# A change to a kernel

A Trainium2 kernel in Tile. Each change is traced through the code before it is run; then its result is given, and at the end why.

## The inputs

From the reference program:

~~~python
D_MODEL = 1024
BATCH = 1
SEQ = 512
DEPTH = 2
GRID_W = 64
HEAD_DIM = 64
A_HEADS = 8
A_KV_HEADS = 2
B_HEADS = 8
B_KV_HEADS = 2
C_HEADS = D_MODEL // HEAD_DIM
Q_BLOCK = 128
WINDOW = 128
NA_KH = 8
NA_KW = 16
MEM_TOKENS = 256
MEM_HEADS = 4
MEM_HEAD_DIM = D_MODEL // MEM_HEADS
D_FF = 256 * ((8 * D_MODEL // 3 + 255) // 256)
ROPE_THETA = 10000.0
LN_EPS = 1e-5
RMS_EPS = 1e-6
ALPHA = (2.0 * DEPTH) ** 0.25
BETA = (8.0 * DEPTH) ** -0.25
N_EVEN = (DEPTH + 1) // 2
N_ODD = DEPTH // 2
A_Q = A_HEADS * HEAD_DIM
A_KV = A_KV_HEADS * HEAD_DIM
B_Q = B_HEADS * HEAD_DIM
B_KV = B_KV_HEADS * HEAD_DIM
AB_IN = A_Q + 2 * A_KV + B_Q + 2 * B_KV
AB_OUT = (A_HEADS + B_HEADS) * HEAD_DIM
AB_SPLITS = [A_Q, A_Q + A_KV, A_Q + 2 * A_KV, A_Q + 2 * A_KV + B_Q, A_Q + 2 * A_KV + B_Q + B_KV]
C_WIDTH = C_HEADS * HEAD_DIM
kernel_name = "hybrid_axial_window_neighbourhood_encoder"
_drawn_inputs = setup_inputs
def setup_inputs(seed: int = 0) -> dict:
    key = jax.random.key(seed)
    ks = jax.random.split(key, 20)
    nrm = jax.random.normal
    f32 = jnp.float32
    d_sc = D_MODEL ** -0.5
    return {
        "x": nrm(ks[0], (BATCH, SEQ, D_MODEL), f32),
        "mem": nrm(ks[1], (BATCH, MEM_TOKENS, D_MODEL), f32),
        "ln_g": 1.0 + 0.02 * nrm(ks[2], (DEPTH, 4, D_MODEL), f32),
        "ln_b": 0.02 * nrm(ks[3], (DEPTH, 4, D_MODEL), f32),
        "ffn_w_gate": nrm(ks[4], (DEPTH, 2, D_MODEL, D_FF), f32) * d_sc,
        "ffn_w_up": nrm(ks[5], (DEPTH, 2, D_MODEL, D_FF), f32) * d_sc,
        "ffn_w_down": nrm(ks[6], (DEPTH, 2, D_FF, D_MODEL), f32) * (D_FF ** -0.5) * BETA,
        "ab_w_in": nrm(ks[7], (N_EVEN, D_MODEL, AB_IN), f32) * d_sc,
        "ab_w_out": nrm(ks[8], (N_EVEN, AB_OUT, D_MODEL), f32) * (AB_OUT ** -0.5) * BETA,
        "ab_q_gain": 1.0 + 0.02 * nrm(ks[9], (N_EVEN, HEAD_DIM), f32),
        "ab_k_gain": 1.0 + 0.02 * nrm(ks[10], (N_EVEN, HEAD_DIM), f32),
        "ab_sink": 0.5 * nrm(ks[11], (N_EVEN, B_HEADS), f32),
        "c_w_in": nrm(ks[12], (N_ODD, D_MODEL, 3 * C_WIDTH), f32) * d_sc,
        "c_w_out": nrm(ks[13], (N_ODD, C_WIDTH, D_MODEL), f32) * (C_WIDTH ** -0.5) * BETA,
        "c_rpb": 0.1 * nrm(ks[14], (N_ODD, C_HEADS, 2 * NA_KH - 1, 2 * NA_KW - 1), f32),
        "mem_w_q": nrm(ks[15], (DEPTH, D_MODEL, D_MODEL), f32) * d_sc,
        "mem_w_kv": nrm(ks[16], (DEPTH, D_MODEL, 2 * D_MODEL), f32) * d_sc,
        "mem_w_o": nrm(ks[17], (DEPTH, D_MODEL, D_MODEL), f32) * d_sc * BETA,
    }
def setup_inputs(seed=0):
    import zlib
    import numpy as np
    out = dict(_drawn_inputs(seed))
    spreads = {}
    factors = {'ab_q_gain': 8.0, 'ab_k_gain': 8.0, 'ab_sink': 8.0, 'c_rpb': 8.0}
    for name, (base, spread) in spreads.items():
        noise = np.random.default_rng([zlib.crc32(name.encode()), seed]).standard_normal(out[name].shape)
        drawn = base * np.exp(spread * noise) if base else spread * noise
        out[name] = __import__('jax').numpy.asarray(drawn.astype(out[name].dtype))
    for name, factor in factors.items():
        out[name] = (out[name] * factor).astype(out[name].dtype)
    return out
~~~

## The kernel

This version passes the check below. Parts that the changes do not touch are left out, as marked.

~~~python
import heapq
import math
from contextlib import ExitStack
import numpy as np
import concourse.bass as bass
import concourse.tile as tile
from concourse import mybir
from concourse._compat import with_exitstack
from concourse.masks import make_identity
F32 = mybir.dt.float32
F32R = mybir.dt.float32r
BF16 = mybir.dt.bfloat16
I32 = mybir.dt.int32
AF = mybir.ActivationFunctionType
ALU = mybir.AluOpType
AX = mybir.AxisListType
P = 128
ADDED = (2, 4)
D = 1024
S = 512
NT = S // P
KB = D // P
DFF = 2816
MEM = 256
GRID_W = 64
ROWS = S // GRID_W
ALPHA = 4.0 ** 0.25
LN_EPS = 1e-5
RMS_EPS = 1e-6
BIG = 1e30
C_BLOCKS = [(0, 24, 0), (8, 32, 1), (24, 32, 1), (40, 24, 2)]
BIAS_W = 32
BIAS_L, BIAS_R = 8, 8
class Op:
    __slots__ = ("engine", "ns", "call", "deps", "users", "wait", "ready", "end", "frees", "index", "rank", "dma")
class Space:
    def __init__(self, bufs):
        self.free = [0.0] * bufs
        self.queue = []
        self.next = 0
class Recorder:
    def __init__(self, graph, name):
        self.graph, self.name = graph, name
    def __getattr__(self, method):
        return lambda *args, **kw: self.graph.record(self.name, method, args, kw)
class Graph:
    LATENCY = {"tensor": 55.0, "vector": 36.0, "scalar": 36.0, "gpsimd": 85.0, "sync": 60.0}
    PATIENT = ("vector", "scalar")
    ENGINES = ("tensor", "vector", "scalar", "gpsimd", "sync")
    def __init__(self, tc):
        self.tc, self.nc = tc, tc.nc
        self.ops, self.spaces, self.tiles = [], {}, {}
        for e in self.ENGINES:
            setattr(self, e, Recorder(self, e))
        self.banks, self.after = None, None
    def tile(self, pool, shape, dtype, tag, name, bufs):
        space = self.spaces.setdefault(tag, Space(bufs))
        t = pool.tile(shape, dtype, tag=tag, name=name, bufs=bufs)
        key = t[:].tensor.name
        info = {"space": space, "users": set(), "log": [], "bank": pool is self.banks}
        self.tiles[key] = info
        space.queue.append(info)
        return t
    @staticmethod
    def extent(ap):
        dims = [list(d) for d in ap.ap]
        step = abs(dims[0][0]) or 1
        p0, lo = divmod(ap.offset, step)
        inner = [d for d in dims[1:] if d[1] > 1 and d[0] != 0]
        lo += sum(d[0] * (d[1] - 1) for d in inner if d[0] < 0)
        inner = sorted((abs(d[0]), d[1]) for d in inner)
        size = 1
        while inner and inner[0][0] <= size:
            size += inner[0][0] * (inner[0][1] - 1)
            inner.pop(0)
        runs = [lo]
        for stride, n in inner:
            runs = [r + stride * i for r in runs for i in range(n)]
        if len(runs) > 16:
            runs, size = [min(runs)], max(runs) + size - min(runs)
        return p0, p0 + dims[0][1], tuple((r, r + size) for r in sorted(runs))
    @staticmethod
    def cost(engine, method, out, ins, kw):
        n = 1
        for d in (out if method != "tensor_reduce" else ins[0]).ap[1:]:
            n *= d[1]
        wide = any(z.space == bass.MemoryType.PSUM for z in ins + [out]) if engine != "sync" else False
        if method == "dma_start":
            return max(n * out.ap[0][1] * 4 / 300.0, 600.0) if engine == "sync" else 600.0
        if engine == "tensor":
            return max((n + 32) / 2.4, 110)
        small = sum(1 for z in ins if z.ap[-1][1] == 1 and n > 1)
        if engine == "vector":
            if method in ("tensor_copy", "tensor_scalar") and not wide:
                n = n / 2
            return n / 0.96 + 152 + 60 * (small > 0) + 83 * ("accum_out" in kw)
        if engine == "scalar":
            return n / 1.2 + (165 if wide else 195) + 95 * small + 190 * ("accum_out" in kw)
        return n * {"tensor_scalar": 2.85, "memset": 0.9}.get(method, 2.2) + {"memset": 60}.get(method, 180)
    def record(self, engine, method, args, kw):
        kw = dict(kw)
        aps = [z for z in list(args) + list(kw.values()) if hasattr(z, "tensor")]
        outs = [kw[k] for k in ("out", "accum_out") if k in kw]
        if "out" not in kw:
            outs.insert(0, args[0])
# ... lines 106 to 113 left out
        if self.after and engine in self.after[1]:
            op.deps.add(self.after[0])
        for z, writes in [(z, False) for z in ins] + [(z, True) for z in outs]:
            info = self.tiles.get(z.tensor.name)
            if info is None:
                continue
            p0, p1, runs = self.extent(z)
            opens = writes and kw.get("start", False)
            keep = []
            for q, w, a0, a1, other in info["log"]:
# ... lines 124 to 135 left out
    def emit(self):
# ... lines 137 to 148 left out
        def release(op, t):
            op.ready = max(op.ready, t)
            op.wait -= 1
            if op.wait == 0:
                heapq.heappush(heaps[op.engine], (op.ready, op.rank, op.index, op))
        def grant(space):
            while space.next < len(space.queue) and space.free:
                info = space.queue[space.next]
                space.next += 1
                if info["users"]:
                    t = heapq.heappop(space.free)
                    for op in info["users"]:
                        release(op, t)
        def arrive(e):
            while heaps[e] and heaps[e][0][0] <= now[e]:
                _, rank, i, op = heapq.heappop(heaps[e])
                heapq.heappush(ready[e], (rank, i, op))
# ... lines 166 to 172 left out
        while done < len(self.ops):
# ... lines 174 to 199 left out
            now[e] = t + op.ns
            late = {"sync": 2600.0, "tensor": 165.0}.get(e, 5000.0 if op.dma else 0.0)
            end = now[e] + late
            done += 1
            for u in op.users:
                release(u, now[e] if e == u.engine and not op.dma else end + self.LATENCY[u.engine])
            touched = set()
            for info in op.frees:
                info["left"] -= 1
                info["at"] = max(info.get("at", 0.0), end)
                if info["left"] == 0:
                    heapq.heappush(info["space"].free, info["at"] + 60.0)
                    touched.add(info["space"])
            for space in touched:
                grant(space)
class Kernel:
    def __init__(self, ctx, tc, a, out):
        self.tc, self.a, self.out = tc, a, out
        self.nc = Graph(tc)
        pool = lambda name, bufs, **kw: ctx.enter_context(tc.tile_pool(name=name, bufs=bufs, **kw))
        self.cst = pool("cst", 1)
        self.big = pool("big", 1)
        self.t2p = pool("t2p", 1)
        self.slp = pool("slp", 1)
        self.sm = pool("sm", 8)
        self.psp = self.nc.banks = pool("psp", 8, space=bass.MemoryType.PSUM)
        self.dram = pool("dram", 1, space=bass.MemoryType.DRAM)
        self.n = 0
        self.keep = False
    def name(self, s):
        self.n += 1
        return f"{s}_{self.n}"
    BUFS = {"t2": 14, "slab": 31, "a": 3, "d": 2, "t": 3}
    def tile(self, pool, shape, dt, tag, bufs=None):
        return self.nc.tile(pool, shape, dt, tag, self.name(tag), bufs or self.BUFS.get(tag, 1))
    def t2(self, dt=F32R, shape=(P, 512)):
        return self.tile(self.t2p, list(shape), dt, "t2")
    def slab(self, dt=F32R, shape=(P, 1024)):
        return self.tile(self.slp, list(shape), dt, "slab")
    def pair(self):
        z = self.slab(F32R, (P, 2, 512))
        return z[:, 0, :], z[:, 1, :]
    def ps(self, tag):
        return self.tile(self.psp, [P, 512], F32, tag)
    def small(self, n, tag, bufs=8):
        return self.tile(self.sm, [P, n], F32, tag, bufs)
    def split(self, src, hi, lo, scale=None):
        nc = self.nc
        if scale is None:
            nc.scalar.copy(hi, src)
            nc.vector.tensor_tensor(out=lo, in0=src, in1=hi.bitcast(F32), op=ALU.subtract)
        else:
            nc.scalar.activation(hi, src, AF.Copy, scale=scale)
            nc.vector.scalar_tensor_tensor(
                out=lo, in0=src, scalar=scale, in1=hi.bitcast(F32), op0=ALU.mult, op1=ALU.subtract
            )
    def mm3(self, ps, st, mv, first, last, **kw):
        mm = self.nc.tensor.matmul
        mm(ps, st[0], mv[0], start=first, stop=False, **kw)
        mm(ps, st[0], mv[1], start=False, stop=False, **kw)
        mm(ps, st[1], mv[0], start=False, stop=last, **kw)
    def wide(self, raw, shape, added=False):
        nc = self.nc
        hi, lo = self.slab(F32R, (P, *shape)), self.slab(F32R, (P, *shape))
        nc.scalar.copy(hi, raw)
        if added:
            nc.scalar.activation(lo, raw, AF.Copy, scale=-1.0)
            nc.gpsimd.dma_start(out=lo, in_=raw, accum_op=ALU.add)
        else:
            nc.vector.tensor_tensor(out=lo, in0=raw, in1=hi.bitcast(F32), op=ALU.subtract)
        return hi, lo
    def weights(self, srcs, shape, added=False):
        raw = self.slab(F32, (P, *shape))
        for part, src in srcs:
            self.nc.sync.dma_start(out=part(raw), in_=src)
        return self.wide(raw, shape, added)
    def w_block(self, w, r0, nr, c0, nc_, added=False):
        src = w[r0 : r0 + nr * P, c0 : c0 + nc_].rearrange("(k p) f -> p k f", p=P)
        return self.weights([(lambda r: r, src)], (nr, nc_), added)
    def w_cols(self, w, c0, added=False):
        return [self.w_block(w, 512 * i, 4, c0, 256, added) for i in range(2)]
    def w_cols512(self, w, c0, added=False):
        return [self.w_block(w, 256 * i, 2, c0, 512, added) for i in range(4)]
    def w_rows(self, w, r0, c0=None, added=False):
        if c0 is not None:
            hi, lo = self.w_block(w, r0, 2, c0, 512, added)
            return [(hi[:, b], lo[:, b]) for b in range(2)]
        got = [self.w_block(w, r0 + P * b, 1, 0, D, added) for b in range(2)]
        return [(hi[:, 0], lo[:, 0]) for hi, lo in got]
    def w_rows_pairs(self, w, r0, c0=None, added=False):
        def block(b, n, cols):
            srcs = []
            for s in range(2):
                r = r0 + 256 * s + 64 * b
                srcs.append(
                    (lambda z, s=s: z[64 * s : 64 * s + 64], w[r : r + 64 * n, cols].rearrange("(b p) f -> p b f", p=64))
                )
            return self.weights(srcs, (n, cols.stop - cols.start), added)
        if c0 is None:
            return [(hi[:, 0], lo[:, 0]) for hi, lo in (block(b, 1, slice(0, D)) for b in range(2))]
        return block(0, 2, slice(c0, c0 + 512))
    def rsqrt(self, sums, n, tag, mean, eps):
        nc = self.nc
        y = self.small(n, tag + "y")
        nc.vector.tensor_scalar(y, sums, mean, eps, ALU.mult, ALU.add)
        nc.gpsimd.tensor_tensor(out=y, in0=y, in1=self.nhalf[:, :n], op=ALU.pow)
        return y
    def to_features(self, t):
# ... lines 308 to 310 left out
        for q in range(2):
# ... lines 312 to 317 left out
            if self.keep:
                if t % 2 == 0:
                    self.quarters[q, t // 2] = self.slab(F32, (P, 4, 256))
                nc.scalar.copy(self.quarters[q, t // 2][:, :, (t % 2) * P : (t % 2) * P + P], ps.rearrange("p (k n) -> p k n", k=4))
    def mix(self, dst, x, y, op, engine="vector"):
        getattr(self.nc, engine).tensor_tensor(out=dst, in0=x, in1=y, op=op)
        return dst
    def mixed_features(self):
        b, quarter = self.quarters, lambda: self.slab(F32, (P, 4, 256))
        t1 = self.mix(quarter(), b[0, 1], b[0, 0], ALU.subtract)
        t2 = self.mix(quarter(), b[1, 1], t1, ALU.subtract)
        part = lambda k, n: [z[:, 4 * k : 4 * k + 4, 256 * n : 256 * n + 256] for z in (self.xh, self.xl)]
        self.right = {1: part(0, 0), 2: part(1, 0), 3: part(1, 1)}
        self.right[6] = self.wide(t2, (4, 256))
        self.right[5] = self.wide(t1, (4, 256))
        t3 = self.mix(b[0, 1], b[1, 1], b[0, 1], ALU.subtract)
        self.right[7] = self.wide(t3, (4, 256))
        t4 = self.mix(b[1, 0], b[1, 0], t2, ALU.subtract)
        self.right[4] = part(0, 1)
        self.split(t4, *self.right[4])
    def xT(self, k, lo, hi):
        return self.xh[:, k, lo:hi], self.xl[:, k, lo:hi]
    def load_ln(self, i):
        got = []
        for name in ("ln_g", "ln_b"):
            z = self.slab(F32)
            self.nc.gpsimd.dma_start(out=z, in_=self.a[name][i : i + 1, :].broadcast_to([P, D]))
            got.append(z)
        return got
    def layer_norm(self, t, st, gb):
        nc = self.nc
        g, b = gb
        x = self.x[t]
        nmu = self.small(1, "nmu")
        nc.vector.tensor_scalar(nmu, st[:, 0:1], st[:, 1:2], -1.0 / D, ALU.add, ALU.mult)
        var = self.small(1, "var")
        nc.scalar.activation(self.junk, x, AF.Square, bias=nmu, scale=1.0, accum_out=var)
        y = self.slab(F32)
        nc.vector.scalar_tensor_tensor(out=y, in0=x, scalar=nmu, in1=g, op0=ALU.add, op1=ALU.mult)
        r = self.rsqrt(var, 1, "ln", 1.0 / D, LN_EPS / ALPHA**2)
        nc.vector.scalar_tensor_tensor(out=x, in0=y, scalar=r, in1=b, op0=ALU.mult, op1=ALU.add)
    def down_bank(self, acts, wts, t, h, coef, tag="d"):
        ps = self.ps(tag)
        for i, (act, w) in enumerate(zip(acts, wts)):
            self.mm3(ps, [z[:, t * P : (t + 1) * P] for z in act], w, i == 0, i == len(acts) - 1)
        v = self.x[t][:, h * 512 : (h + 1) * 512]
        self.nc.vector.scalar_tensor_tensor(out=v, in0=ps, scalar=coef, in1=v, op0=ALU.mult, op1=ALU.add)
    def down(self, acts, wts, coef, ln=None):
        nc = self.nc
        n = len(acts)
        for t in range(NT):
            st = self.small(2, "st") if ln else None
            for h in range(2):
                ps = self.ps("d")
                for i in range(n):
                    a = [z[:, t * P : (t + 1) * P] for z in acts[i]]
                    w = [z[:, h * 512 : (h + 1) * 512] for z in wts[i]]
                    self.mm3(ps, a, w, i == 0, i == n - 1)
                v = self.x[t][:, h * 512 : (h + 1) * 512]
                acc = {"accum_out": st[:, h : h + 1]} if ln else {}
                nc.vector.scalar_tensor_tensor(out=v, in0=ps, scalar=coef, in1=v, op0=ALU.mult, op1=ALU.add, **acc)
            if ln:
                self.layer_norm(t, st, ln["gb"])
                self.keep = ln["keep"]
                if ln["last"]:
                    dst = self.out.rearrange("(r c) d -> c r d", c=GRID_W)[16 * t : 16 * t + 16]
                    nc.sync.dma_start(out=dst, in_=self.x[t])
                else:
                    self.to_features(t)
    def project(self, w, b, ps, lo, hi):
        for k in range(KB):
            st = [z[:, k % 4, b * P : (b + 1) * P] for z in w[k // 4]]
            self.mm3(ps[:, lo:hi], st, self.xT(k, lo, hi), k == 0, k == KB - 1)
    def gated(self, pg, pu, n=512, dst=None):
        nc = self.nc
        sg = self.t2(F32)
        nc.scalar.activation(sg[:, :n], pg, AF.Silu)
        if dst is None:
            nc.vector.tensor_tensor(out=sg[:, :n], in0=pu, in1=sg[:, :n], op=ALU.mult)
        else:
            halves = lambda z: z[:, :n].rearrange("p (s n) -> p s n", s=2)
            nc.vector.tensor_tensor(out=dst, in0=halves(pu), in1=halves(sg), op=ALU.mult)
        return sg
# ... lines 401 to 429 left out
    def hidden(self, wg, wu, c0, dst):
        nc = self.nc
        w = {}
        for name, z, r in (("11", wg, 0), ("21", wu, 0), ("22", wu, 512), ("12", wg, 512)):
            w[name] = self.slab(F32, (P, 4, 256))
            nc.sync.dma_start(out=w[name], in_=z[r : r + 512, c0 : c0 + 256].rearrange("(k p) f -> p k f", p=P))
        shape, new = (4, 256), lambda: self.slab(F32, (P, 4, 256))
        left = {1: self.wide(w["11"], shape, 1 in ADDED)}
        s1 = self.mix(new(), w["21"], w["22"], ALU.add)
        left[2] = self.wide(w["12"], shape, 2 in ADDED)
        s2 = self.mix(new(), s1, w["11"], ALU.subtract)
        left[6] = self.wide(s2, shape, 6 in ADDED)
        left[5] = self.wide(s1, shape, 5 in ADDED)
        s3 = self.mix(w["21"], w["11"], w["21"], ALU.subtract)
        left[7] = self.wide(s3, shape, 7 in ADDED)
        s4 = self.mix(s2, w["12"], s2, ALU.subtract)
        left[3] = self.wide(s4, shape, 3 in ADDED)
        left[4] = self.wide(w["22"], shape, 4 in ADDED)
        def product(m, ps, first):
            for b in range(2):
                for k in range(4):
                    st = [z[:, k, b * P : (b + 1) * P] for z in left[m]]
                    mv = [z[:, k, :] for z in self.right[m]]
                    self.mm3(ps[:, b * 256 : b * 256 + 256], st, mv, first and b == k == 0, k == 3, skip_group_check=True)
        pa, pb, pc = self.ps("a"), self.ps("a"), self.ps("a")
        v, u, y = (self.t2(F32) for _ in range(3))
        flat = lambda z: z.rearrange("p b n -> p (b n)")
        product(1, pa, True)
# ... lines 458 to 474 left out
    def split_pair(self, z):
        hi, lo = self.pair()
        if len(z.shape) == 3:
            self.split(z, *(y.rearrange("p (s n) -> p s n", s=z.shape[1]) for y in (hi, lo)))
        else:
            self.split(z, hi, lo)
        return hi, lo
    def down_fast(self, h1, h2, w, r1, r2, coef, u2):
# ... lines 483 to 486 left out
        def mix(dst, x, y, op):
            nc.vector.tensor_tensor(out=dst, in0=x, in1=y, op=op)
            return dst
        bs = {}
        for name, r, c in (("11", r1, 0), ("12", r1, 512), ("22", r2, 512), ("21", r2, 0)):
            z = self.slab(F32, (P, 2, 512))
            nc.sync.dma_start(out=z, in_=w[r : r + 256, c : c + 512].rearrange("(b p) f -> p b f", p=P))
            bs[name] = z
        wide = lambda z: self.wide(z, (2, 512))
        left, right = {}, {}
        left[1] = self.split_pair(a11)
        right[1] = wide(bs["11"])
        t1 = mix(self.slab(F32, (P, 2, 512)), bs["12"], bs["11"], ALU.subtract)
        t2 = mix(self.slab(F32, (P, 2, 512)), bs["22"], t1, ALU.subtract)
        t3 = mix(bs["12"], bs["22"], bs["12"], ALU.subtract)
        s1 = mix(self.t2(F32), a21, a22, ALU.add)
        s2 = mix(self.t2(F32), s1, a11, ALU.subtract)
        left[6], right[6] = self.split_pair(s2), wide(t2)
        hh, hl = wide(h2.rearrange("p s b n -> p s (b n)"))
        left[2], left[4] = (hh[:, 0], hl[:, 0]), (hh[:, 1], hl[:, 1])
        right[2] = wide(bs["21"])
        t4 = mix(bs["21"], bs["21"], t2, ALU.subtract)
        left[5], right[5] = self.split_pair(s1), wide(t1)
        s3 = mix(self.t2(F32), a11, a21, ALU.subtract)
        left[7], right[7] = self.split_pair(s3), wide(t3)
        s4 = mix(self.t2(F32), a12, s2, ALU.subtract)
        left[3], right[3] = self.split_pair(s4), wide(bs["22"])
        right[4] = wide(t4)
# ... lines 515 to 517 left out
        if first:
            u2 = self.slab(F32, (P, 2, 512))
        into = {
            1: lambda b: u2[:, b], 6: lambda b: u2[:, b], 2: lambda b: x[b][:, n1], 5: lambda b: x[2 + b][:, n2],
# ... lines 522 to 524 left out
        for m, tag in ((1, "d"), (6, "t"), (2, 1), (5, "t"), (7, "d"), (3, 5), (4, 7)):
            for b in range(2):
# ... lines 527 to 533 left out
                if m == 1 and first:
                    nc.scalar.activation(v, ps, AF.Copy, scale=coef)
                else:
                    nc.vector.scalar_tensor_tensor(out=v, in0=ps, scalar=coef, in1=v, op0=ALU.mult, op1=ALU.add)
        return u2
    def ffn(self, i, ln_i, last, aside=None):
        nc = self.nc
        wg, wu, wd = (self.a[n][i] for n in ("ffn_w_gate", "ffn_w_up", "ffn_w_down"))
        coef, u2 = 0.5 / ALPHA, None
        for g in range(4):
            h1, h2 = (self.slab(F32, (P, 2, 2, 256)) for _ in range(2))
            if g == 0:
                self.ffn_by_tokens(wg, wu, i == 0, h1)
                self.mixed_features()
            else:
                self.hidden(wg, wu, 256 * g, h1)
            self.hidden(wg, wu, 1024 + 256 * g, h2)
            u2 = self.down_fast(h1, h2, wd, 256 * g, 1024 + 256 * g, coef, u2)
            if g == 0 and aside:
                nc.after = [op for op in nc.ops if op.dma][-1], {"sync"}
                aside()
                nc.after = None
        for t, h in ((0, 1), (2, 0), (2, 1), (1, 1), (3, 0), (3, 1)):
            v = self.x[t][:, h * 512 : (h + 1) * 512]
            nc.gpsimd.tensor_tensor(out=v, in0=v, in1=u2[:, t % 2], op=ALU.add)
        acts, ws = [], []
        for g in range(8, 11):
            both = self.hidden(wg, wu, 256 * g, self.slab(F32, (P, 2, 2, 256)))
            acts += [self.split_pair(both[:, :, b]) for b in range(2)]
            if g == 9:
                continue
            rows = [8] if g == 8 else [9, 10]
            gb = self.load_ln(ln_i) if g == 10 else None
            ws = [z for r in rows for z in self.w_rows(wd, 256 * r)]
            self.down(acts, ws, coef, {"gb": gb, "last": last, "keep": i == 1} if g == 10 else None)
            acts = []
    def transposed(self, parts):
        ps = self.ps("t")
        for lo, n, src in parts:
            self.nc.tensor.transpose(ps[:, lo : lo + n], src, self.ident[:n, :n])
        return ps
    def split_t2(self, ps, lo=0, hi=512, scale=None):
        h, l = self.pair()
        self.split(ps[:, lo:hi], h[:, lo:hi], l[:, lo:hi], scale)
        return h, l
    def normalise(self, u, r, on_vector):
        if on_vector and u.shape[1] > 256:
            return self.nc.vector.tensor_scalar(u, u, r, None, ALU.mult)
        engine = self.nc.vector if on_vector else self.nc.gpsimd
        engine.tensor_tensor(out=u, in0=u, in1=r.broadcast_to(list(u.shape)), op=ALU.mult)
    def softmax(self, u, rows, mn, lo, n, sums=None, on_vector=False):
        nc = self.nc
        l = self.small(1, "l")
        nc.scalar.activation(u[:rows, :n], sums if sums is not None else u[:rows, :n], AF.Exp, bias=mn[:rows], scale=-1.0, accum_out=l[:rows])
        nc.vector.reciprocal(l[:rows], l[:rows])
        self.normalise(u[:rows, lo:n], l[:rows], on_vector)
    def rope(self, src, n_heads, tab, t, dst):
# ... lines 591 to 593 left out
        c = cs[:, 0:1, :].broadcast_to([P, n_heads, 64])
        tmp = self.t2(F32)
        sv = src.rearrange("p (h d) -> p h d", d=64)
        tv = tmp[:, :w].rearrange("p (h d) -> p h d", d=64)
        for half in range(2):
# ... lines 599 to 601 left out
            )
        m = self.t2(F32)
        mv = m[:, :w].rearrange("p (h d) -> p h d", d=64)
        nc.vector.tensor_tensor(out=mv, in0=sv, in1=c, op=ALU.mult)
# ... lines 606 to 608 left out
    def rms(self, ps, n_heads):
        nc = self.nc
        w = n_heads * 64
        sq = self.t2(F32)
        nc.scalar.activation(sq[:, :w], ps, AF.Square)
        sums = self.small(8, "rh")[:, :n_heads]
        nc.vector.tensor_reduce(out=sums, in_=sq[:, :w].rearrange("p (h d) -> p h d", d=64), axis=AX.X, op=ALU.add)
        r = self.rsqrt(sums, n_heads, f"rms{n_heads}", 1.0 / 64, RMS_EPS)
# ... lines 617 to 623 left out
    def padded(self):
        tiles = [self.slab(F32R, (P, NT, 2, P)) for _ in range(2)]
        for z in tiles:
            self.nc.gpsimd.memset(z.bitcast(F32), 0.0)
        return tiles
    def mixer_ab(self, ln_i, last):
        nc, a = self.nc, self.a
        w_in, w_out = a["ab_w_in"], a["ab_w_out"]
        room = []
        def halves():
            if not room:
                z = self.slab(F32, (P, 2, 512))
                room.extend([z[:, 0, :], z[:, 1, :]])
            return room.pop(0)
        nc.after = [op for op in nc.ops if op.engine == "sync"][-1], {"sync"}
        tabs = {}
        for name, gain in (("q", "ab_q_gain"), ("k", "ab_k_gain"), ("b", None)):
            tab = halves()
            tab = tab.rearrange("p (t d) -> p t d", t=NT)
            src = a["rope_1d"] if gain is None else a["rope_2d"]
            for t in range(NT):
                nc.sync.dma_start(out=tab[:, t, :], in_=src.rearrange("(r c) d -> c r d", c=GRID_W)[16 * t : 16 * t + 16])
            if gain:
                gn = self.small(128, "gain", 1)
                nc.sync.dma_start(out=gn[:, 0:64], in_=a[gain][0:1, :].broadcast_to([P, 64]))
                for h in range(2):
                    nc.sync.dma_start(
                        out=gn[:, 64 + 32 * h : 96 + 32 * h],
                        in_=a[gain][0:1, 32 - 32 * h : 64 - 32 * h].broadcast_to([P, 32]),
                    )
                for t in range(NT):
                    nc.gpsimd.tensor_tensor(out=tab[:, t, :], in0=tab[:, t, :], in1=gn, op=ALU.mult)
            tabs[name] = tab
        nsink = self.small(8, "nsink", 1)
        nc.sync.dma_start(out=nsink, in_=a["ab_sink"][0:1, :].broadcast_to([P, 8]))
        nc.vector.tensor_scalar(nsink, nsink, -1.0, None, ALU.mult)
        nc.after = None
        def proj(ps, t, w, ks=range(KB)):
            for k in ks:
                st = self.xT(k, t * P, (t + 1) * P)
                mv = [z[:, k % 2, :] for z in w[k // 2]]
                self.mm3(ps, st, mv, k == 0, k == KB - 1)
            return ps
        def pairs(z, s=None):
            v = z.rearrange("p (pr s d) -> p s pr d", s=2, d=64)
            return v if s is None else v[:, s]
        def value(src, vp, t, n=1):
            dst = []
            for z in vp:
                v = z[:, t].rearrange("p v c -> p (v c)")
                dst.append(bass.AP(v.tensor, v.offset, [list(v.ap[0]), [256, n], [192, 2], [1, 64]]))
            self.split(src.rearrange("p (t v c) -> p t v c", t=n, v=2), *dst)
        def by_rows(z, natural):
            return z.rearrange("p (c r) -> p r c", r=ROWS) if natural else z
        def queries(tiles, pr, natural):
            ps = self.transposed([(t * P, P, tiles[t][:, pr * P : (pr + 1) * P]) for t in range(NT)])
            both = self.pair()
            for s, z in enumerate(both):
                own, other = slice(64 * s, 64 * s + 64), slice(64 - 64 * s, 128 - 64 * s)
                shape = lambda y: y.rearrange("p (r c) -> p r c", r=ROWS) if natural else y
                src = by_rows(ps[own], natural)
                nc.scalar.activation(shape(z[own]), src, AF.Copy, scale=-0.125)
                nc.vector.scalar_tensor_tensor(
                    out=shape(z[other]), in0=src, scalar=-0.125, in1=shape(z[own].bitcast(F32)), op0=ALU.mult, op1=ALU.subtract
                )
            return both
        def keys(tile_, natural):
            got = []
            for s in range(2):
                ps = self.transposed([(t * P, P, tile_[:, t, s].rearrange("p c d -> p (c d)")) for t in range(NT)])
                both = self.pair()
                shape = lambda y: y.rearrange("p (r c) -> p r c", r=ROWS) if natural else y
                self.split(by_rows(ps, natural), *(shape(z) for z in both))
                got.append(both)
            return got
        w0, w1 = self.w_cols512(w_in, 0), self.w_cols512(w_in, 512)
        qa, qb, va = [halves() for _ in range(NT)], [halves() for _ in range(NT)], self.padded()
        ka, kb = (self.slab(F32, (P, NT, 2, 2, 64)) for _ in range(2))
        for cg, t in ((0, 0), (0, 1), (0, 2), (1, 0), (0, 3), (1, 1), (1, 2), (1, 3)):
            ps = proj(self.ps("a"), t, w1 if cg else w0)
# ... lines 704 to 710 left out
        def scores(q, k, t, lo, n):
            ps = self.ps("a")
            for i in range(2):
                nc.tensor.matmul(ps[:, :n], q[:, t * P : (t + 1) * P], k[i][:, lo : lo + n], start=i == 0, stop=i == 1)
            return ps
        def weights_a(pr, s):
            if s == 0:
                q[0] = queries(qa, pr, False)
            p = {}
            for t in range(NT):
                ps = scores(q[0][s], kA[s], t, 0, S)
                mn = self.small(1, "mn")
                nc.vector.tensor_reduce(out=mn, in_=ps, axis=AX.X, op=ALU.min)
                u = self.t2(F32)
                self.softmax(u, P, mn, 0, S, sums=ps, on_vector=t == 0)
                for kk in range(NT):
                    p[t, kk] = u[:, kk * P : (kk + 1) * P]
            return p
        def weights_b(pr, s):
            if s == 0:
                q[0] = queries(qb, pr, True)
            p = {}
            for t in range(NT):
                b0, b1 = max(t - 1, 0), min(t + 2, NT)
                n = (b1 - b0) * P
                ps = scores(q[0][s], kB[s], t, b0 * P, n)
                u = self.t2(F32)
                head = nsink[:, s * 4 + pr : s * 4 + pr + 1]
                nc.gpsimd.tensor_copy(u[:, 0:1], head)
                mn = self.small(1, "mn")
                m0 = (b0 - t + 1) * P
                nc.vector.tensor_tensor_reduce(
                    out=u[:, 1 : 1 + n], in0=ps[:, :n], in1=self.band[:, m0 : m0 + n], scale=1.0, scalar=head,
                    op0=ALU.add, op1=ALU.min, accum_out=mn,
                )
                self.softmax(u, P, mn, 1, 1 + n)
                for kk in range(b0, b1):
                    p[t, kk] = u[:, 1 + (kk - b0) * P : 1 + (kk - b0 + 1) * P]
            return p
        def turned(p):
            got = []
            for kk in range(NT):
                ts = [t for t in range(NT) if (t, kk) in p]
                pt = self.transposed([(t * P, P, p[t, kk]) for t in ts])
                lo, hi = ts[0] * P, (ts[-1] + 1) * P
                got.append((lo, hi, [z[:, lo:hi] for z in self.split_t2(pt, lo, hi)]))
            return got
        def attend(po, s, pts, vp):
            for kk, (lo, hi, pt) in enumerate(pts):
                v = [z[:, kk, s, :] for z in vp]
                self.mm3(po[:, lo:hi], v, pt, s == 0 and kk == 0, s == 1 and kk == NT - 1, skip_group_check=True)
        w2 = self.w_cols512(w_in, 1024)
        vt, vt_, qb_ = self.t2(F32), [], {}
        def last_columns(t, half):
            if half == 0:
                qb_[t] = self.ps("d")
            ps = proj(qb_[t], t, w2, range(4 * half, 4 * half + 4))
            if half == 1:
                self.rope(ps[:, 0:256], 4, tabs["b"], t, pairs(qb[t], 1))
                self.rope(ps[:, 256:384], 2, tabs["b"], t, kb[:, t])
                nc.scalar.copy(vt[:, t * P : (t + 1) * P], ps[:, 384:512])
        def values_turned():
            ps = self.transposed([(t * P, P, vt[:, t * P : (t + 1) * P]) for t in range(NT)])
            vt_.append(self.t2(F32))
            nc.scalar.copy(vt_[0].rearrange("p (r c) -> p r c", r=ROWS), by_rows(ps, True))
        def values_b():
            value(self.transposed([(t * P, P, vt_[0][:, t * P : (t + 1) * P]) for t in range(NT)]), vb, 0, NT)
        def share(h, t):
            self.down_bank(acts[:4], [[z[:, b] for z in wa[h][b0]] for b0 in range(2) for b in range(2)], t, h, 1.0 / ALPHA)
        def half_rows(h):
            wa[h] = [self.w_rows_pairs(w_out, 128 * b, 512 * h) for b in range(2)]
# ... lines 782 to 797 left out
        for n, (f, v, pr, s) in enumerate(heads):
# ... lines 799 to 804 left out
            if s == 1:
                if n < 8:
                    acts.append(self.split_t2(po))
                else:
# ... lines 809 to 812 left out
                    acts.append((h, l))
            for g in aside.get(n, []):
                g()
        gb = self.load_ln(ln_i)
        ws = [z for b in range(2) for z in self.w_rows_pairs(w_out, 512 + 128 * b)]
        self.down(acts[4:], ws, 1.0 / ALPHA, {"gb": gb, "last": last, "keep": False})
    def bias_tables(self):
        g = self.a["rpb_g"]
        row = ROWS * (BIAS_L + BIAS_R + 31)
        self.bias = []
        for head in range(16):
            z = self.tile(self.dram, [P, BIAS_W * ROWS], F32, f"bias{head}")
            src = bass.AP(g.tensor, g.offset + head * ROWS * row + 15 * ROWS, [[row, ROWS], [-ROWS, 16], [1, BIAS_W * ROWS]])
            self.nc.sync.dma_start(out=z.rearrange("(c r) f -> r c f", r=ROWS), in_=src)
            self.bias.append(z)
    def mixer_c(self, ln_i, last):
        nc, a = self.nc, self.a
        w_in, w_out = a["c_w_in"], a["c_w_out"]
        ends = [self.slab(F32R, (P, KB, P)) for _ in range(2)]
        def values(grp, t):
            if t == 0:
                wv[0] = self.w_cols(w_in, 2 * D + 256 * grp)
                vp[grp] = [self.slab(F32R, (P, 2, 4, 2, 64)) for _ in range(2)]
                if grp == 0:
                    for dst, lo in ((slice(64, 128), 0), (slice(0, 64), 448)):
# ... lines 838 to 846 left out
        def queries(pair, first=False):
# ... lines 848 to 850 left out
            for lo, hi in [(0, 128), (128, 256), (256, 512)] if first else [(0, 512)]:
                self.project(wq[0], pair % 2, ps, lo, hi)
            parts = self.t2(), self.t2()
            self.split(ps, *parts, scale=-0.125)
            qs[pair] = self.pair()
            for s, z in enumerate(qs[pair]):
                for i, part in enumerate(parts):
                    nc.sync.dma_start(
                        out=z[64 * i : 64 * i + 64].bitcast(F32), in_=part[64 * s : 64 * s + 64].bitcast(F32)
                    )
        def keys(pair, first=False):
# ... lines 862 to 864 left out
            for lo, hi in [(0, 256), (256, 512)] if first else [(0, 512)]:
                self.project(wk[0], pair % 2, ps, lo, hi)
            parts = self.t2(), self.t2()
            self.split(ps, *parts)
            ks[pair] = [self.pair() for _ in range(2)]
            for s, both in enumerate(ks[pair]):
                for z, part in zip(both, parts):
                    for i in range(2):
                        nc.sync.dma_start(
                        out=z[64 * i : 64 * i + 64].bitcast(F32), in_=part[64 * s : 64 * s + 64].bitcast(F32)
                    )
        def biases(pair):
            table, inner = self.t2(F32), self.t2(F32)
            got = []
            for s in range(2):
                tab = table[:, s * 256 : s * 256 + 256]
                nc.gpsimd.dma_start(out=tab, in_=self.bias[2 * pair + s])
                outer = self.t2(F32)
                dst = [outer[:, 0:192], inner[:, s * 256 : s * 256 + 256], outer[:, 192:384]]
                for i, off in enumerate((64, 0, 0)):
# ... lines 885 to 893 left out
        def weights_of(pair):
            got = []
            for q, k, table in zip(qs.pop(pair), ks.pop(pair), biases(pair)):
                both = [self.t2(F32), self.t2(F32)]
                nc.gpsimd.memset(both[0][:, 0:64], 0.0)
                nc.gpsimd.memset(both[1][:, 448:512], 0.0)
                l = self.small(4, "l4")
                us = []
                for t, (kc, w, kind) in enumerate(C_BLOCKS):
# ... lines 903 to 921 left out
        def turned(us):
            pts = []
            for u in us:
                part = lambda t, j: u[t][:, j * P : (j + 1) * P]
                banks = [
                    [part(0, 1), part(1, 0), part(1, 1), part(2, 0)],
                    [part(2, 1), part(3, 0), part(0, 0), part(3, 1)],
                ]
                got = [self.split_t2(self.transposed([(i * P, P, z) for i, z in enumerate(bank)])) for bank in banks]
                pts.append(got)
            return pts
        def attend(pts, pair):
            pos = [self.ps("d") for _ in range(2)]
            for s, po in enumerate(pos):
                for j in range(4):
                    dst = po[:, j * P : j * P + 256] if j < 3 else po.rearrange("p (c n) -> p c n", c=4)[:, 0:4:3]
                    v = vp[pair // 2][j // 2][:, j % 2, 2 * (pair % 2) + s].rearrange("p z c -> p (z c)")
                    for i, z in enumerate(pts[s][j // 2]):
# ... lines 940 to 943 left out
                        )
            o = self.t2(F32)
            for s, po in enumerate(pos):
                y = o[64 * s : 64 * s + 64]
# ... lines 948 to 950 left out
        def share(n):
            h, t = divmod(n, 4)
            if t == 0:
                wo[h] = [z for r in range(2) for z in self.w_rows(w_out, 256 * r, 512 * h)]
            self.down_bank(acts[:4], wo[h], t, h, 1.0 / ALPHA, "a")
# ... lines 956 to 986 left out
    def memory_turned(self):
        raw = [self.slab(F32) for _ in range(2)]
        for m, z in enumerate(raw):
            self.nc.sync.dma_start(out=z, in_=self.a["mem"][m * P : (m + 1) * P])
        self.mt = []
        for kk in range(4):
            ps = self.transposed(
                [(j * 256 + m * P, P, raw[m][:, (2 * kk + j) * P : (2 * kk + j + 1) * P]) for j in range(2) for m in range(2)]
            )
            self.mt.append(self.split_t2(ps))
    def memory(self, i, ln_i, last):
# ... lines 998 to 1000 left out
        memT = lambda k, lo, hi: [z[:, (k % 2) * 256 + lo : (k % 2) * 256 + hi] for z in mt[k // 2]]
        def project(head):
            wk, wv = self.w_cols(w_kv, 256 * head), self.w_cols(w_kv, D + 256 * head)
            ps = self.ps("a")
            for b in range(2):
# ... lines 1006 to 1016 left out
            v = self.split_t2(ps)
            wq = self.w_cols(w_q, 256 * head)
            q = []
            for b in range(2):
                ps = self.ps("a")
                for lo, hi in [(0, 256), (256, 512)] if head == 0 else [(0, 512)]:
                    self.project(wq, b, ps, lo, hi)
                q.append(self.split_t2(ps, scale=-1.0 / 16))
            return kt, v, q
        def weights_of(kt, q):
            p = []
            for tt in range(2):
                ps = self.ps("a")
                for j in range(2):
                    t = 2 * tt + j
                    for b in range(2):
# ... lines 1033 to 1038 left out
                        )
                mn = self.small(2, "mn2")
                nc.vector.tensor_reduce(out=mn, in_=ps.rearrange("p (j m) -> p j m", j=2), axis=AX.X, op=ALU.min)
                u = self.t2(F32)
                for j in range(2):
                    c = slice(j * 256, j * 256 + 256)
# ... lines 1045 to 1050 left out
                pt = self.transposed(
                    [(t * P, P, p[t // 2][:, (t % 2) * 256 + kb * P : (t % 2) * 256 + (kb + 1) * P]) for t in range(NT)]
                )
                pts.append(self.split_t2(pt))
            got = []
            for db in range(2):
                po = self.ps("d")
                for kb in range(2):
                    c = kb * 256 + db * P
                    self.mm3(po, [z[:, c : c + P] for z in v], pts[kb], kb == 0, kb == 1)
                got.append(self.split_t2(po))
            return got
        acts = []
        kt, v, q = project(0)
        for head in range(4):
            p, now = weights_of(kt, q), v
            if head < 3:
                kt, v, q = project(head + 1)
            else:
                self.down(acts[:4], self.w_rows(w_o, 0) + self.w_rows(w_o, 256), 1.0 / ALPHA)
            acts += attend(p, now)
        gb = self.load_ln(ln_i)
        self.down(acts[4:], self.w_rows(w_o, 512) + self.w_rows(w_o, 768), 1.0 / ALPHA, {"gb": gb, "last": last, "keep": True})
    def load_x(self, t):
        src = self.a["x"].rearrange("(r c) d -> c r d", c=GRID_W)[16 * t : 16 * t + 16]
        self.nc.sync.dma_start(out=self.x[t], in_=src)
    def masks(self):
        self.band = self.tile(self.cst, [P, 384], F32, "band")
        self.nc.sync.dma_start(out=self.band, in_=self.a["band"])
        self.near = self.tile(self.cst, [P, 3, 32], F32, "near")
        self.nc.sync.dma_start(out=self.near, in_=self.a["near"])
    def run(self, phases=8):
        nc, a = self.nc, self.a
        self.ident = self.tile(self.cst, [P, P], F32, "ident")
        make_identity(self.tc.nc, self.ident)
        self.xh = self.tile(self.big, [P, KB, S], F32R, "xh")
        self.xl = self.tile(self.big, [P, KB, S], F32R, "xl")
        self.x = []
        for t in range(NT):
            self.x.append(self.tile(self.big, [P, D], F32, f"x{t}"))
        self.nhalf = self.tile(self.cst, [P, 8], F32, "nhalf")
        nc.gpsimd.memset(self.nhalf, -0.5)
        self.junk = self.tile(self.cst, [P, D], BF16, "junk")
        steps = [
            lambda last: self.ffn(0, 0, last, self.masks),
            lambda last: self.mixer_ab(1, last),
            lambda last: self.memory(0, 2, last),
            lambda last: self.ffn(1, 3, last, self.bias_tables),
            lambda last: self.ffn(2, 4, last),
            lambda last: self.mixer_c(5, last),
            lambda last: self.memory(1, 6, last),
            lambda last: self.ffn(3, 7, last),
        ]
        for i in range(phases):
            steps[i](i == phases - 1)
        nc.emit()
@with_exitstack
def tile_encoder(ctx: ExitStack, tc: tile.TileContext, a: dict, out: bass.AP, phases=8):
    Kernel(ctx, tc, a, out).run(phases)
def _rope(pos, dim):
    inv = np.float32(10000.0) ** (-np.arange(0, dim, 2, dtype=np.float32) / np.float32(dim))
    return pos[:, None] * inv[None, :]
def _table(ang):
    c, s = np.cos(ang.astype(np.float64)), np.sin(ang.astype(np.float64))
    return np.concatenate([c, c, -s, s], axis=1).astype(np.float32)
def _constants():
    n = np.arange(S)
    row, col = (n // GRID_W).astype(np.float32), (n % GRID_W).astype(np.float32)
    two = np.concatenate([_rope(row, 32), _rope(col, 32)], axis=1)
    q, k = np.arange(P)[:, None], np.arange(384)[None, :] - P
    band = np.where(np.abs(k - q) <= 128, 0.0, BIG).astype(np.float32)
    near = np.full((P, 3, 32), BIG, np.float32)
    for i, (qc, kc) in enumerate([(0, 0), (16, 8), (48, 40)]):
# ... lines 1124 to 1126 left out
        near[:, i, :] = np.where((key >= start[:, None]) & (key < start[:, None] + 16), 0.0, BIG)
    return {"rope_2d": _table(two), "rope_1d": _table(_rope(n.astype(np.float32), 64)), "band": band, "near": near}
def _layout(inputs):
    v = {k: np.ascontiguousarray(np.asarray(z)) for k, z in inputs.items()}
# ... lines 1131 to 1153 left out
def kernel(**inputs):
    import concourse.bacc as bacc
    from concourse.bass_utils import run_bass_kernel_spmd
    arrays = _layout(inputs)
    nc = bacc.Bacc("TRN2", target_bir_lowering=False, num_devices=1)
    a = {k: nc.dram_tensor(k, v.shape, mybir.dt.from_np(v.dtype), kind="ExternalInput").ap() for k, v in arrays.items()}
    out = nc.dram_tensor("out", (S, D), F32, kind="ExternalOutput").ap()
    with tile.TileContext(nc) as tc:
        tile_encoder(tc, a, out)
    r = run_bass_kernel_spmd(nc, [arrays], core_ids=[0])
    return r.results[0]["out"].reshape(1, S, D)
~~~

## The check

Each version is built for the chip and then run in the instruction-level simulator with its race detector on. The run must end, and the outputs must be finite and agree with the reference within bounds. A version can fail by a data race, a semaphore race, a deadlock, NaN or inf, wrong values, a read of memory that it has not written, or a refusal by the build. The simulator fills memory that was never written with NaN and refuses most reads of bytes that still belong to an earlier tile. Tile gives a tile its slot at its first write; tiles of one tag take their slots in the order in which the code first writes them, while other ready work may be reordered; a deadlock over slots is found when the kernel is built.

## Change 1, to the kernel above

~~~diff
--- before.py
+++ after.py
@@ -15,7 +15,7 @@
 ALU = mybir.AluOpType
 AX = mybir.AxisListType
 P = 128
-ADDED = (2, 4)
+ADDED = (1, 2, 4)
 D = 1024
 S = 512
 NT = S // P
@@ -229,7 +229,7 @@
     def name(self, s):
         self.n += 1
         return f"{s}_{self.n}"
-    BUFS = {"t2": 14, "slab": 31, "a": 3, "d": 2, "t": 3}
+    BUFS = {"t2": 8, "slab": 35, "u": 5, "d": 3}
     def tile(self, pool, shape, dt, tag, bufs=None):
         return self.nc.tile(pool, shape, dt, tag, self.name(tag), bufs or self.BUFS.get(tag, 1))
     def t2(self, dt=F32R, shape=(P, 512)):
@@ -240,8 +240,8 @@
         z = self.slab(F32R, (P, 2, 512))
         return z[:, 0, :], z[:, 1, :]
     def ps(self, tag):
-        return self.tile(self.psp, [P, 512], F32, tag)
-    def small(self, n, tag, bufs=8):
+        return self.tile(self.psp, [P, 512], F32, "d" if tag == "d" else "u")
+    def small(self, n, tag, bufs=6):
         return self.tile(self.sm, [P, n], F32, tag, bufs)
     def split(self, src, hi, lo, scale=None):
         nc = self.nc
@@ -351,7 +351,7 @@
         nmu = self.small(1, "nmu")
         nc.vector.tensor_scalar(nmu, st[:, 0:1], st[:, 1:2], -1.0 / D, ALU.add, ALU.mult)
         var = self.small(1, "var")
-        nc.scalar.activation(self.junk, x, AF.Square, bias=nmu, scale=1.0, accum_out=var)
+        nc.scalar.activation(self.t2(BF16, (P, D)), x, AF.Square, bias=nmu, scale=1.0, accum_out=var)
         y = self.slab(F32)
         nc.vector.scalar_tensor_tensor(out=y, in0=x, scalar=nmu, in1=g, op0=ALU.add, op1=ALU.mult)
         r = self.rsqrt(var, 1, "ln", 1.0 / D, LN_EPS / ALPHA**2)
@@ -654,6 +654,8 @@
                 for t in range(NT):
                     nc.gpsimd.tensor_tensor(out=tab[:, t, :], in0=tab[:, t, :], in1=gn, op=ALU.mult)
             tabs[name] = tab
+        band = self.t2(F32)[:, :384]
+        nc.sync.dma_start(out=band, in_=a["band"])
         nsink = self.small(8, "nsink", 1)
         nc.sync.dma_start(out=nsink, in_=a["ab_sink"][0:1, :].broadcast_to([P, 8]))
         nc.vector.tensor_scalar(nsink, nsink, -1.0, None, ALU.mult)
@@ -740,7 +742,7 @@
                 mn = self.small(1, "mn")
                 m0 = (b0 - t + 1) * P
                 nc.vector.tensor_tensor_reduce(
-                    out=u[:, 1 : 1 + n], in0=ps[:, :n], in1=self.band[:, m0 : m0 + n], scale=1.0, scalar=head,
+                    out=u[:, 1 : 1 + n], in0=ps[:, :n], in1=band[:, m0 : m0 + n], scale=1.0, scalar=head,
                     op0=ALU.add, op1=ALU.min, accum_out=mn,
                 )
                 self.softmax(u, P, mn, 1, 1 + n)
@@ -1075,8 +1077,6 @@
         src = self.a["x"].rearrange("(r c) d -> c r d", c=GRID_W)[16 * t : 16 * t + 16]
         self.nc.sync.dma_start(out=self.x[t], in_=src)
     def masks(self):
-        self.band = self.tile(self.cst, [P, 384], F32, "band")
-        self.nc.sync.dma_start(out=self.band, in_=self.a["band"])
         self.near = self.tile(self.cst, [P, 3, 32], F32, "near")
         self.nc.sync.dma_start(out=self.near, in_=self.a["near"])
     def run(self, phases=8):
@@ -1090,7 +1090,6 @@
             self.x.append(self.tile(self.big, [P, D], F32, f"x{t}"))
         self.nhalf = self.tile(self.cst, [P, 8], F32, "nhalf")
         nc.gpsimd.memset(self.nhalf, -0.5)
-        self.junk = self.tile(self.cst, [P, D], BF16, "junk")
         steps = [
             lambda last: self.ffn(0, 0, last, self.masks),
             lambda last: self.mixer_ab(1, last),
~~~

### Trace

1. The diff in order.
 - `ADDED` gains 1, so `left[1]` in `hidden` takes the accumulating DMA path.
 - `BUFS`: t2 14 to 8, slab 31 to 35, PSUM tags a 3, d 2, t 3 become u 5, d 3.
 - `ps` maps every tag except "d" to "u"; `small` goes from 8 to 6 buffers by default.
 - `layer_norm` writes its unread squares to a BF16 [P, 1024] t2 tile, not `junk`.
 - `mixer_ab` loads `band` into a t2 tile; `tensor_tensor_reduce` reads that name.
 - `masks` loses the band load, and `run` loses `junk`.

2. PSUM space. Before: 3 + 2 + 3 = 8 banks. After: 5 + 3 = 8. The tuple in `down_fast` holds integers 1, 5 and 7; how they are used is in left-out lines. Any value passed to `ps` now lands in "d" or "u", so no third tag can arise there. The total stays at 8.

3. SBUF space, in bytes per partition. Before: t2 14 x 2048 = 28672, slab 31 x 4096 = 126976, big 16384 + 16384 + 4 x 4096 = 49152, cst 512 + 1536 + 384 + 32 + 2048 = 4512. After: t2 16384, slab 143360, big 49152, cst 928. Sums without `sm`: 209312 before, 209824 after, a growth of 512. In `sm`, a small tag padded to 32 bytes drops from 256 to 192, saving 64. Printed default-count tags are st, nmu, var, lny, rh, l, mn, l4, mn2 and at least one rms tag: ten, saving at least 640. The new total is at least 128 bytes below the passing one. Ten tags at 192 plus `gain` 512 and `nsink` 32 give 2464, hence 212288 against about 208 KiB. Further unseen default tags only widen the saving relative to the passing version. It fits.

4. Is the BF16 t2 tile larger than its slot? 1024 x 2 = 2048 bytes, equal to 512 x 4. The output is SBUF for ScalarE and has the shape of `x`. Nothing reads it; `accum_out=var` is unchanged. `record` registers `out` from `args[0]`, so the slot is freed when the activation ends.

5. `ADDED` with 1. `wide` runs `nc.scalar.copy(hi, raw)`, then `activation(lo, raw, Copy, scale=-1.0)`, then `gpsimd.dma_start(out=lo, in_=raw, accum_op=ALU.add)`. The Trainium skill ties accumulate to GpSimd-issued DMA, which this is, and warns of another access to the accumulated bytes in flight. Writer before it: the activation on `lo`. Readers after it: the matmuls. Tile tracks both through the tile's accesses. Could `raw` change while the DMA reads it? `w["11"]` is read again by `s2` and `s3`, but `s3` writes `w["21"]`; no printed line overwrites `w["11"]`. Value: -round(raw) + raw equals raw - hi, if rounding is symmetric in sign, the same form already used for 2 and 4. This place closes.

6. `band`. `band = self.t2(F32)[:, :384]` is filled by `nc.sync.dma_start(out=band, in_=a["band"])`, 384 columns from a 384-column table. In `weights_b`, t=0: b0=0, b1=2, n=256, m0=128, columns 128 to 384. t=1: b0=0, n=384, m0=0. t=3: b0=2, n=256, m0=0. All are inside and written before use. The slice's tensor is the tile, so `self.tiles.get(z.tensor.name)` finds it. No printed line still reads `self.band` or `self.junk`. In `masks`, `near` still issues a DMA.

7. Is t2 = 8 enough in `mixer_ab`? `band` holds one slot from the start to the last `weights_b`. `weights_a` fills four `u` tiles, and `turned` needs all four for each kk. One head needs 5 with band, and `vt` makes 6, `vt_[0]` 7 briefly. `rope` tmp and m are transient. One head alone fits.

8. Suppose the left-out loop lines record head n+1's weights before `turned` of head n. Then band 1 + vt 1 + 4 + 4 = 10 tiles are wanted and two wait. Their scores sit in "u" banks: with the merged tag, these two banks are queued ahead of head n's transposes. Are five banks enough? 5 - 2 = 3 remain, the transposes of head n run in them, their readers write slabs, and the u tiles free. No cycle at that depth.

9. FFN. `hidden` takes pa, pb, pc: 3 of 5 "u" banks, with v, u, y in t2: 3 of 8. `down_fast` takes s1 to s4 in t2: s2 lives until s4, s1 until `split_pair(s1)`; at most four. Its "t" banks are emptied by `scalar_tensor_tensor`. `memory` uses one u per two token tiles, so two per head, four with overlap. `last_columns` keeps one "d" bank over two halves, and "d" grew to 3.

10. `mixer_c` is the tightest. `biases` makes table, inner and two outers: 4. `weights_of` makes two `both` tiles per head: 4 more. That is 8, and table needs only its copies before it frees, so one pair completes inside 8. `queries` and `keys` parts are transient, read by DMAs into slabs.

11. Correction to the ease of step 10: if four `u` tiles of the previous pair are still held when the next pair is recorded, 4 + inner + two outers leaves one slot, and scores could pile up in "u" banks ahead of the previous pair's transposes. Whether `turned(us)` is recorded before the next `weights_of` stands in left-out lines. `turned` and `attend` are separate functions, which permits turning first. In that order the transposes are queued ahead and free the tiles. No printed line establishes a cycle.

12. Do the order of grants and the final program agree? `grant` hands slots in `space.queue` order and refills after a tile's users are done. The left-out part of `emit` is not guessed at; the printed bookkeeping limits live tiles to the slot count.

13. `small` at 6: mn and l live per token tile from reduce to exp or normalise, with four per head; `st`, `nmu`, `var` one per t. A waiting seventh holds up nothing that an earlier one needs in printed lines.

14. Weighing. Space, operands, values and initial writes close. The remaining risk is a slot cycle between t2 at 8 and the shared "u" banks, chiefly in `mixer_c`, resting on unseen lines. The riskiest new access, `band`, is closed by its DMA into `band` before `weights_b`. The forecast is a pass, with deadlock as the main alternative.

Verdict before the run: it passes the check (chance of passing: 70 in 100).

### Result

The version passed the check. It also gave the right result on a Trainium2 chip.

## Why change 1 passed

A near version deadlocked:

~~~text
DeadlockException: Deadlock detected!
Tile slab_157_235 (needed by I-4552, InstDMACopy from kernel.py::112) is waiting for a slot of tag 'slab' of pool 'slp' (bufs=31); all of that tag's slots are held by slab_100_178, slab_103_181, slab_104_182, slab_105_183, slab_107_185, slab_108_186, slab_109_187, slab_111_189, slab_112_190, slab_113_191, slab_114_192, slab_116_194, slab_129_207, slab_130_208, slab_131_209, slab_132_210, slab_133_211, slab_136_214, slab_137_215, slab_147_225, slab_148_226, slab_155_233, slab_156_234, slab_53_131, slab_54_132, slab_55_133, slab_56_134, slab_57_135, slab_58_136, slab_88_166, slab_99_177.
[cut]
~~~

From that version to this one (the hunks that bear on the fault; 7 others are left out):

~~~diff
--- before.py
+++ after.py
@@ -56,5 +56,5 @@
     def tile(self, pool, shape, dtype, tag, name, bufs):
         space = self.spaces.setdefault(tag, Space(bufs))
-        t = pool.tile(shape, dtype, tag=tag, name=name, bufs=min(bufs,{'t2':14,'slab':31,'a':3,'d':2,'t':3}.get(tag,bufs)))
+        t = pool.tile(shape, dtype, tag=tag, name=name, bufs=bufs)
         key = t[:].tensor.name
         info = {"space": space, "users": set(), "log": [], "bank": pool is self.banks}
@@ -230,5 +230,5 @@
         self.n += 1
         return f"{s}_{self.n}"
-    BUFS = {"t2": 14, "slab": 50, "a": 3, "d": 2, "t": 3}
+    BUFS = {"t2": 8, "slab": 35, "u": 5, "d": 3}
     def tile(self, pool, shape, dt, tag, bufs=None):
         return self.nc.tile(pool, shape, dt, tag, self.name(tag), bufs or self.BUFS.get(tag, 1))
~~~

`Graph` orders the whole program against its own model of the slots. `Space(bufs)` fills `free`, and `grant` lets a tile's users run only after a slot is popped. A tile returns its slot when `info["left"] == 0`. The order reached is therefore one that the modelled number of slots can carry.

Tile must then carry that order with its real slots. In the passing version one number feeds both: `space = self.spaces.setdefault(tag, Space(bufs))` and `pool.tile(shape, dtype, tag=tag, name=name, bufs=bufs)`. With slab 35, t2 8, u 5 and d 3, model and pool agree, and the merged PSUM tags still make 8 banks.

The near version broke that equality. `BUFS` said slab 50, while `min(bufs,{...'slab':31...}.get(tag,bufs))` gave the pool 31. The model could issue work needing up to 50 live slabs. The message shows `slab_157_235` waiting with `bufs=31` and 31 holders listed. Likely the operations that would free holders stand behind I-4552 in the emitted order; the message does not name them. The deciding rule comes from the code, and the message fits it: the slot count used for ordering may not exceed the pool's, unless the order reached never needs more live tiles of the tag than the pool has slots.

The trace in hindsight. The forecast was right. Step 12 came nearest to the deciding fact: it relied on `grant` keeping live tiles to the slot count. It never compared `Space(bufs)` with the `bufs` given to `pool.tile`, which is what makes that bookkeeping true of Tile's slots. Step 3's total with its ten tags recounts to 209824 + 2464 = 212288, under about 208 KiB. Steps 8 and 11 tested t2 and "u" under supposed recording orders, step 10 counted the t2 tiles of one pair alone, and steps 2, 8, 11 and 12 leaned on left-out lines. The pass settles the doubt of step 14 about a slot cycle in `mixer_c`: the build found none.

To carry over. When a kernel orders its own instructions against modelled slots and a change edits the buffer counts, check that for every tag the model's count is no larger than the one passed to the pool, then check that the pools fit in memory.
